# Two-layer transformer trunk with gated recurrence, latent attention and expert routing

A Trainium2 kernel in Tile, and a series of changes to it. Each change is traced through the code, then its result is given.

The kernel keeps the activations of 256 tokens in `xT` and runs a mixer and an expert stage for each of two layers. TensorE multiplies weight units split into a high and a low part, GpSimd and VectorE do elementwise work, ScalarE evaluates the activations, and SP loads the weights. PSUM is one pool of eight `bank` tiles; SBUF slots are shared by tag, and `free`, `blocked` and `issue` decide which weight section is fetched next. The gated recurrence fills `attn` first on its diagonal and then over seven levels of doubling block size, interleaved with softmax attention units and filler projections. Dependencies tracked on the tiles order the engines, and generators in `aside` spread side work over the calls of `tick`.

## The inputs

The reference program's inputs, by name, type and shape:

~~~text
x: float32 [1, 256, 1024]
c: float32 [1, 1024]
positions: int32 [1, 256]
ada_w: float32 [2, 1024, 6144]
ada_b: float32 [2, 6144]
norm1_g: float32 [2, 1024]
w_in: float32 [2, 1024, 4768]
hg_lb_logits: float32 [2, 512]
hg_norm_g: float32 [2, 512]
q_norm_g: float32 [2, 384]
w_q_up: float32 [2, 384, 768]
kv_norm_g: float32 [2, 256]
w_kv_up: float32 [2, 256, 1024]
w_br_a: float32 [2, 512, 1024]
w_br_b: float32 [2, 512, 1024]
w_out: float32 [2, 1024, 1024]
norm2_g: float32 [2, 1024]
w_router: float32 [1024, 16]
router_bias: float32 [16]
w_gate: float32 [2, 16, 1024, 512]
w_up: float32 [2, 16, 1024, 512]
w_down: float32 [2, 16, 512, 1024]
final_g: float32 [1024]
~~~

## The kernel

This version passes the check below. Parts that the changes do not touch are left out, as marked.

~~~python
from contextlib import ExitStack
import numpy as np
import concourse.bass as bass
import concourse.tile as tile
from concourse import mybir
from concourse._compat import with_exitstack
F32 = mybir.dt.float32
F32R = mybir.dt.float32r
U8 = mybir.dt.uint8
BF16 = mybir.dt.bfloat16
I32 = mybir.dt.int32
AF = mybir.ActivationFunctionType
ALU = mybir.AluOpType
AX = mybir.AxisListType
ENG = mybir.EngineType
P = 128
T = 256
NT = T // P
D = 1024
J = D // P
DEPTH = 2
EPS = 1e-6
HEADS = 4
LEVELS = (1, 2, 4, 8, 16, 32, 64)
MH = 8
NOPE = 64
ROPE = 32
DQK = NOPE + ROPE
MV = 64
QL = 384
KVL = 256
E = 16
NG = 4
CAP = 64
F = 512
FJ = F // P
IN_COLS = 4768
C_Q, C_F, C_V, C_HG, C_CQ, C_KV, C_KR, C_G = 0, 512, 1024, 1536, 2048, 2432, 2688, 2720
N_LAT = QL + KVL + ROPE
NW = 4
SEC = 8192
HALF = SEC // 2
QUART = SEC // 4
QD = D // 4
BIG = 1e30
MAGIC = 12582912.0
INV2PI = 0.15915494309189535
PI2_A, PI2_B, PI2_C = 6.28125, 0.0019350051879882812, 3.019916e-07
PI_F = 3.1415925
_VEC = [("ident", P), ("iota", CAP), ("mb", 64), ("swap", P), ("inv", 1), ("sgn", 1), ("four", 1), ("lt4", 16),
# ... lines 51 to 53 left out
_AT = {}
for _n, _w in _VEC:
    _AT[_n] = (sum(w for m, w in _VEC[:len(_AT)]), _w)
N_VEC = sum(w for _, w in _VEC)
N_MSK = P * (len(LEVELS) + 2)
SECTIONS = ("qf", "vg", "ga", "gb", "br", "out")
def _constants():
# ... lines 61 to 63 left out
    c["iota"] = np.tile(1 + np.arange(CAP), (P, 1))
# ... lines 65 to 72 left out
    c["lt4"] = np.tile((k[None, :] < k[:, None]).reshape(1, 16), (P, 1))
# ... lines 74 to 79 left out
def _rows(w, lead=0):
    *a, r, n = w.shape
    k = r // P
    w = w.reshape(*a, k, P, n)
    return np.moveaxis(w, -2, -3)
def _lay_out(v):
    parts, msk = _constants()
    def cols(a):
        a = a.reshape(-1, P)
        return a.T
# ... lines 90 to 98 left out
    def pick(*spans):
        return np.concatenate([w_in[..., a:b] for a, b in spans], axis=-1)
# ... lines 101 to 122 left out
def _ap(t, dims):
    return bass.AP(tensor=t.tensor, offset=t.offset, ap=[t.ap[0]] + [list(d) for d in dims])
@with_exitstack
def trunk(ctx: ExitStack, tc: tile.TileContext, x, pos, vec_in, msk_in, lat_in, wb, wq_in, wkv_in, ada_in, we,
# ... lines 127 to 129 left out
    one = ctx.enter_context(tc.tile_pool(name="one", bufs=1))
    wk = ctx.enter_context(tc.tile_pool(name="wk", bufs=1))
    ps = ctx.enter_context(tc.tile_pool(name="ps", bufs=8, space=bass.MemoryType.PSUM))
    uid = [0]
    def nm(s):
        uid[0] += 1
        return f"{s}_{uid[0]}"
    def bank():
        return ps.tile([P, 512], F32, tag="bank", name=nm("bank"))
    def t2(name, shape=None, dt=F32):
        return wk.tile(shape or [P, 2, T], dt, tag="t2", bufs=6, name=nm(name))
    def solo(tag, shape, dt=F32):
        return wk.tile(shape, dt, tag=tag, bufs=1, name=nm(tag))
    def mm(o, l, r, start, stop):
        pe.matmul(o, l, r, start=start, stop=stop)
    size = {t: HALF for t in ("A0", "A1", "B0", "B1", "C0", "C1", "x0", "x1")}
# ... lines 146 to 149 left out
    def fetch(key, tag, src, at=0, cuts=1):
        assert tag in free, (key, tag)
        free.discard(tag)
        n = src.shape[-1]
        t = wk.tile([P, size[tag]], F32, tag=tag, bufs=1, name=nm("_".join(map(str, key)) + tag))
        o = t if len(src.shape) == 2 else t.rearrange("p (q n) -> p q n", n=n)
        for c in range(cuts):
            c = slice(c * n // cuts, (c + 1) * n // cuts)
            nc.sync.dma_start(o[..., c], src[..., c])
        held.setdefault(key, []).append((at, t, tag))
    vec = one.tile([P, N_VEC], F32, name="vec")
    nc.sync.dma_start(vec, vec_in)
    def v_(name, i=0, n=None):
        o, w = _AT[name]
        return vec[:, o + i:o + (i + n if n else w)]
    xT = one.tile([P, J, T], F32, name="xT")
# ... lines 166 to 168 left out
    msk = one.tile([P, len(LEVELS) + 1, P], U8, name="msk")
    ident, swap = v_("ident"), v_("swap")
    first = {(i, q): wk.tile([P, HALF], F32, tag=t, bufs=1, name=f"first{i}{q}")
             for i, q, t in ((1, 0, "B1"), (0, 0, "B0"), (1, 2, "C0"), (0, 2, "x0"))}
    def first_load(h):
        for q in (h, h + 1):
            for i in (1, 0):
                nc.sync.dma_start(first[i, h][:, (q - h) * QUART:(q - h + 1) * QUART], ada_in[0, i, q])
# ... lines 177 to 183 left out
    def issue():
        while todo and not todo[0]:
            todo.pop(0)
        for n, part in enumerate(todo[:2]):
            while part:
                key = part[0]
                if key[0] == "sec":
                    tags = ("A0", "A1", "B0") if key[2] in ("lat", "qf") else ("A0", "A1")
                elif key[1] > layer[0] or n and todo[0] and (todo[0][0][0] == "moe" or todo[0][0][2] in ("lat", "qf")):
                    break
                else:
                    tags = ("B0", "B1", "C0", "C1", "x0", "x1") + (() if n and todo[0] else ("A0", "A1"))
                s = [t for t in tags if t in free and t not in blocked]
                if not s:
                    break
                part.pop(0)
                if key[0] == "sec":
                    _, l, name, h = key
                    fetch(key, s[0], lat_in[l, h] if name == "lat" else wb[l, SECTIONS.index(name), h])
                    if key == ("sec", 0, "lat", 0):
                        first_load(2)
                else:
                    _, l, p, i, h = key
                    fetch(key[:4], s[0], we[l, p, i][:, h * HALF:(h + 1) * HALF], h * HALF,
                          cuts=2 if p == E // 2 - 1 else 1)
            if part and part[0][0] == "moe":
                break
        while atodo:
            key = atodo[0]
            tags = ("r0", "r1") if len(atodo) % 2 else ("B1",)
            if not free.issuperset(tags):
                break
            for n, t in enumerate(tags):
                src = ada_in[key[1], key[2], key[3] + n:key[3] + n + 2 // len(tags)].rearrange("q p n -> p q n")
                fetch(key, t, src, n)
            atodo.pop(0)
    def early(l):
        at = HALF
        for t in ("vm", "attn", "r1"):
            free.add(t)
            fetch(("moe", l, 0, 0), t, we[l, 0, 0][:, at:at + size[t]], at)
            at += size[t]
    def take(*key):
        return held[key][0][1]
    def done(*key):
        free.update(tag for _, _, tag in held.pop(key))
        issue()
    def spent(l, p, i, upto):
        keep = []
        for at, t, tag in held["moe", l, p, i]:
            if at + t.shape[1] <= upto:
                free.add(tag)
            else:
                keep.append((at, t, tag))
        held["moe", l, p, i] = keep
        issue()
    def own(*tags):
        for t in tags:
            assert t in free, t
            blocked.add(t)
    def disown(*tags):
        blocked.difference_update(tags)
        issue()
    def section(l, name):
        def cols(k, c):
            w = take("sec", l, name, c // 512).rearrange("p (k n) -> p k n", k=J)
            return w[:, k:k + 4, c % 512:c % 512 + P]
        return cols
    def expert(l, p, i, j, q, c0):
        n = F if i < 2 else D
        o = (2 * j + q) * n + c0
        at, t, _ = max((x for x in held["moe", l, p, i] if x[0] <= o), key=lambda x: x[0])
        return t[:, o - at:o - at + 512]
    ones = one.tile([P, P], F32, name="ones")
    gp.memset(ones, 1.0)
    epsb = one.tile([P, 1], F32, name="epsb")
    gp.memset(epsb, EPS)
    onesb = one.tile([P, P], BF16, name="onesb")
    gp.memset(onesb, 1.0)
    ca = one.tile([P, J], F32, name="ca")
    ac.activation(ca, v_("c"), AF.Silu)
    mod = [one.tile([P, 6, J], F32, name=f"mod{l}") for l in range(DEPTH)]
    def ada_sum(l, s, q, w, part):
        b = bank()
        for j in range(J):
            g = 32 * (j % 4)
            pe.matmul(b[g:g + 32, :QD], ca[:, j:j + 1].to_broadcast([P, 32]), w[:, j * QD:(j + 1) * QD],
                      start=j < 4, stop=j >= 4, tile_position=(0, g))
        ac.copy(part, b[:, :QD])
        return l, s, q, part, v_("four")
    def ada_finish(l, s, q, part, col):
        b = bank()
        for j in range(2):
            mm(b[:, j:j + 1], part[:, j * P:(j + 1) * P], col, True, True)
        ve.tensor_add(mod[l][:, s, 2 * q:2 * q + 2], b[:, :2], v_("adab", (l * 6 + s) * J + 2 * q, 2))
    def ada_steps(sections, cycle, wait):
        last = []
        for _ in range(wait):
            yield
        for l, s, q in ((*a, q) for a in sections for q in (0, 2)):
            we, wo = (t[:, i * QUART:(i + 1) * QUART] for _, t, g in held["ada", l, s, q]
                      for i in range(t.shape[1] // QUART))
            acc = wk.tile([P, 2, QD], F32, tag="acc", bufs=2, name=nm("acc"))
            wj = we.rearrange("p (j n) -> p j n", j=J)
            gp.tensor_tensor(wj, wj, ca.unsqueeze(2).to_broadcast([P, J, QD]), ALU.mult)
            for k in (4, 2, 1):
                k *= QD
                gp.tensor_tensor(we[:, :k] if k > QD else acc[:, 0], we[:, :k], we[:, k:2 * k], ALU.add)
            yield
            for j in range(J):
                wj, cj, a = wo[:, j * QD:(j + 1) * QD], ca[:, j:j + 1], acc[:, 1]
                if j:
                    op = ve.scalar_tensor_tensor(a, wj, cj, a, op0=ALU.mult, op1=ALU.add)
                else:
                    op = ve.tensor_scalar(a, wj, cj, None, op0=ALU.mult)
                tc.keep_in_program_order(op)
                if j % 2:
                    yield
            for a in last:
                ada_finish(*a)
            last = [(l, s, q + i, acc[:, i], ones[:, 0:1]) for i in range(2)]
            for _ in range(cycle - 5):
                yield
            done("ada", l, s, q)
        for a in last:
            ada_finish(*a)
    def warm(col, func=AF.Sqrt):
        w = wk.tile([P, 1], F32, tag="warm", bufs=2, name=nm("warm"))
        ac.activation(w, col, func, bias=epsb, scale=0.0)
    def square_sum(b, q):
        sq = t2("sq")
        ac.activation(sq, xT[:, 2 * q:2 * q + 2, :], AF.Square)
        for i in range(2):
            mm(b[:, :T], ones, sq[:, i, :], q + i == 0, q + i == 4)
    def rstd(b):
        r = t2("rstd", [P, T])
        ac.activation(r, b[:, :T], AF.Sqrt, bias=epsb, scale=1.0 / D)
        ve.reciprocal(r, r)
        return r
    def normed(b):
        r = rstd(b)
        hs = []
        for j in range(0, J, 2):
            hs.append(t2("h"))
            ve.tensor_mul(hs[-1], xT[:, j:j + 2, :], r.unsqueeze(1).to_broadcast([P, 2, T]))
        return hs
    def split(hi, lo, src, eng=ve):
        ac.copy(hi, src)
        eng.tensor_tensor(lo, src, hi, ALU.subtract)
    lb = one.tile([P, 2, HEADS], F32, name="lb")
    oml = one.tile([P, 2, HEADS], F32, name="oml")
    tri = one.tile([P, P], BF16, name="tri")
    cosT = one.tile([P, T], F32, name="cosT")
    sinT = one.tile([P, T], F32, name="sinT")
    def tables():
# ... lines 339 to 342 left out
        for o, off, add in ((cosT, 0.25, 1.5707963267948966), (sinT, 0.0, 0.0)):
# ... lines 344 to 349 left out
            if add:
                ve.tensor_scalar(o, o, add, None, op0=ALU.add)
            ve.tensor_scalar(o, o, PI_F, -PI_F, op0=ALU.min, op1=ALU.max)
            ac.activation(o, o, AF.Sin)
        ve.tensor_scalar(sinT, sinT, v_("sgn"), None, op0=ALU.mult)
        lbt = t2("lbt", [P, 4, HEADS])
        lbe, lbm, lbs = lbt[:, 0:2], lbt[:, 2], lbt[:, 3]
        lg = v_("lbl").rearrange("p (l h) -> p l h", l=2)
        ve.tensor_max(lbm, lg[:, 0], lg[:, 1])
        for l in range(2):
            ve.tensor_sub(lbe[:, l], lg[:, l], lbm)
        ac.activation(lbe, lbe, AF.Exp)
        ve.tensor_add(lbs, lbe[:, 0], lbe[:, 1])
        ve.reciprocal(lbs, lbs)
        for l in range(2):
            ve.tensor_mul(lbe[:, l], lbe[:, l], lbs)
# ... lines 366 to 369 left out
    def masks():
        trif, mskf = t2("trif", [P, P]), solo("vm", [P, len(LEVELS) + 1, P])
        nc.sync.dma_start(trif, msk_in[:, N_MSK - P:])
        nc.sync.dma_start(mskf, msk_in[:, :N_MSK - P].rearrange("p (n t) -> p n t", t=P))
        gp.tensor_copy(tri, trif)
        gp.tensor_copy(msk, mskf)
    tables()
    b = bank()
    for q in range(4):
        square_sum(b, q)
    hs0 = normed(b)
    def first_mod(h):
        last = None
        for q in (h, h + 1):
            for i in (1, 0):
                part = wk.tile([P, QD], F32, tag="acc", bufs=2, name=nm("part"))
                part = ada_sum(0, i, q, first[i, h][:, (q - h) * QUART:(q - h + 1) * QUART], part)
                if last:
                    ada_finish(*last)
                last = part
        ada_finish(*last)
    def mixer(l, hs, after):
        own("B1", "C0", "C1", "x0", "x1")
        layer[0] = l
        issue()
        wq, wqr = solo("o9", [P, 3, MH * NOPE]), solo("attn", [P, 3, MH * ROPE])
        n = 3 * MH * NOPE
        nc.sync.dma_start(wq, wq_in[l, :, :n].rearrange("p (k n) -> p k n", k=3))
        nc.sync.dma_start(wqr, wq_in[l, :, n:].rearrange("p (k n) -> p k n", k=3))
        HG, GQ = (wk.tile([P, HALF], F32, tag=t, bufs=1, name=nm(t)) for t in ("C0", "C1"))
        fT, qs, hg, vh = (HG[:, i * 1024:(i + 1) * 1024].rearrange("p (h t) -> p h t", h=HEADS) for i in range(4))
        vhv = HG[:, 3072:4096].rearrange("p (t n) -> p t n", t=NT)
        ga = GQ[:, 0:2048].rearrange("p (j t) -> p j t", j=J)
        wkv = GQ[:, 0:2048].rearrange("p (k n) -> p k n", k=2)
        QK = GQ[:, 2048:4096].rearrange("p (a h t) -> p a h t", a=2, h=HEADS)
        nc.sync.dma_start(wkv, wkv_in[l].rearrange("p (k n) -> p k n", k=2))
        sh1, sc1, g1 = (mod[l][:, s, :] for s in (0, 1, 2))
        hh = solo("hA", [P, J, T], F32R)
        hl = solo("hB", [P, J, T], F32R)
        a = wk.tile([P, J], F32, tag="acol", bufs=2, name=nm("acol"))
        n1g = v_("n1g", l * J, J)
        def modulate(j):
            js, h = slice(j, j + 2), hs[j // 2]
            ve.scalar_tensor_tensor(a[:, js], sc1[:, js], 1.0, n1g[:, js], op0=ALU.add, op1=ALU.mult)
            for i in range(2):
                k = j + i
                ac.activation(hh[:, k, :], h[:, i, :], AF.Identity, bias=sh1[:, k:k + 1], scale=a[:, k:k + 1])
                ve.tensor_scalar(h[:, i, :], h[:, i, :], a[:, k:k + 1], sh1[:, k:k + 1], op0=ALU.mult, op1=ALU.add)
            ve.tensor_tensor(hl[:, js, :], h, hh[:, js, :], ALU.subtract)
        aside = []
        def tick():
            for g in list(aside):
                if next(g, aside) is aside:
                    aside.remove(g)
        W = solo("x1", [P, NW, 2, 4, P], F32R)
        unit = [0]
        def wunit(src):
            u = unit[0] % NW
            unit[0] += 1
            v = [W[:, u, i] for i in range(2)]
            if src.shape[1] < 4:
                v = [a.rearrange("p k n -> p (k n)").rearrange("p (k n) -> p k n", k=2) for a in v]
            if len(src.shape) == 4:
                split(*(a.rearrange("p k (d n) -> p k d n", d=4) for a in v), src)
            else:
                split(*v, src)
            tick()
            return v
        def product(w, x, k0, o, first, last):
            wh, wl = w
            for k in range(4):
                for q, (a, b) in enumerate(((wh, x[0]), (wh, x[1]), (wl, x[0]))):
                    pe.matmul(o, a[:, k, :], b[:, k0 + k, :], start=first and k == 0 and q == 0,
                              stop=last and k == 3 and q == 2)
        def dense(w, c0, x, o, ks=(0, 4), kx=0):
            for n, k in enumerate(ks):
                product(wunit(w(k, c0)), x, k - kx, o, n == 0, n == len(ks) - 1)
        def pair(w, c0, x, **kw):
            b = bank()
            for i in range(2):
                dense(w, c0 + i * P, x, b[:, i * T:(i + 1) * T], **kw)
            return b
        def gemm(lhs, rhs, n, o):
            for k in range(n):
                mm(o, lhs(k), rhs(k), k == 0, k == n - 1)
        hx = (hh, hl)
        k0 = QL + KVL
        cq = HG[:, 3072:3840].rearrange("p (b t) -> p b t", b=3)
        ckv = HG[:, 2048:2560].rearrange("p (b t) -> p b t", b=2)
        lat = [cq[:, 0, :], cq[:, 1, :], cq[:, 2, :], ckv[:, 0, :], ckv[:, 1, :]]
        bs = [bank() for _ in range(6)]
        for h in (0, 2):
            if l == 0:
                first_mod(h)
            for j in (2 * h, 2 * h + 2):
                modulate(j)
        for k in (0, 4):
            w = take("sec", l, "lat", k // 4)[:, :4 * N_LAT].rearrange("p (k n) -> p k n", k=4)
            for i in range(6):
                if i < 5:
                    src = w[:, :, i * P:(i + 1) * P]
                else:
                    src = w[:, :, k0:k0 + ROPE].unsqueeze(2).to_broadcast([P, 4, 4, ROPE])
                product(wunit(src), hx, k, bs[i][:, :T], k == 0, k == 4)
            done("sec", l, "lat", k // 4)
            if k == 0:
                atodo.extend(("ada", *a, q) for a in ada_at[l] for q in (0, 2))
                issue()
        if l == 0:
            masks()
        aside.append(ada_steps(ada_at[l], *((7, 8) if l == 0 else (9, 4))))
        for i in range(5):
            ac.copy(lat[i], bs[i][:, :T])
        kr = t2("kr")
        ac.copy(kr[:, 0, :], bs[5][:, :T])
        qkT = solo("x0", [P, 2, MH, T])
        qT, kT = qkT[:, 0], qkT[:, 1]
        def kr_rope():
            b = bank()
            mm(b[:, :T], swap, kr[:, 0, :], True, True)
            rows = slice(64, 96)
            ve.tensor_mul(kr[rows, 1, :], kr[rows, 0, :], cosT[rows])
            ve.tensor_mul(kr[rows, 0, :], b[rows, :T], sinT[rows])
            ve.tensor_add(kr[rows, 0, :], kr[rows, 0, :], kr[rows, 1, :])
            ac.copy(kT[rows], kr[rows, 0, :].unsqueeze(1).to_broadcast([32, MH, T]))
        w = section(l, "qf")
        for i in range(2):
            b = pair(w, 256 * i, hx)
            ac.activation(fT[:, 2 * i:2 * i + 2, :], b, AF.Sigmoid)
            if i == 0:
                kr_rope()
        done("sec", l, "qf", 0)
        for h in range(HEADS):
            ve.tensor_scalar(fT[:, h, :], fT[:, h, :], oml[:, l, h:h + 1], lb[:, l, h:h + 1],
                             op0=ALU.mult, op1=ALU.add)
        b = bank()
        for i in range(5):
            if i in (0, 2, 3):
                sq = t2("lsq")
                n = 1 if i == 2 else 2
                ac.activation(sq[:, :n, :], ckv if i == 3 else cq[:, i:i + n, :], AF.Square)
            mm(b[:, :T] if i < 3 else b[:, T:], ones, sq[:, i % 2 if i < 3 else i - 3, :],
               i in (0, 3), i in (2, 4))
        r = t2("lr")
        ac.activation(r[:, 0, :], b[:, :T], AF.Sqrt, bias=epsb, scale=1.0 / QL)
        ac.activation(r[:, 1, :], b[:, T:], AF.Sqrt, bias=epsb, scale=1.0 / KVL)
        ve.reciprocal(r, r)
        for i in range(5):
            gcol = v_("qng", 3 * l + i, 1) if i < 3 else v_("kvng", 2 * l + i - 3, 1)
            ve.scalar_tensor_tensor(lat[i], lat[i], gcol, r[:, i // 3, :],
                                    op0=ALU.mult, op1=ALU.mult)
        for i in range(2):
            b = pair(w, 512 + 256 * i, hx)
            ac.activation(qs[:, 2 * i:2 * i + 2, :], b, AF.Silu)
        done("sec", l, "qf", 1)
        ve.tensor_scalar(QK[:, 1], fT, -1.0, 1.0, op0=ALU.mult, op1=ALU.add)
        ve.tensor_scalar(qs, qs, P ** -0.5, None, op0=ALU.mult)
        ve.tensor_mul(QK[:, 0], qs, fT)
        rb_, sb_ = bank(), bank()
        for i in range(2):
            gemm(lambda k: wqr[:, k, i * P:(i + 1) * P], lambda k: lat[k], 3, rb_[:, i * T:(i + 1) * T])
        qr = t2("qr")
        ac.copy(qr, rb_)
        def up(wt, xs, dst):
            for i in range(2):
                b = bank()
                for h in range(2):
                    n = 2 * i + h
                    gemm(lambda k: wt[:, k, n * P:(n + 1) * P], lambda k: xs[k], len(xs), b[:, h * T:(h + 1) * T])
                for q in range(2):
                    ac.copy(dst[0:64, 4 * i + q:4 * i + q + 3:2, :],
                            b[64 * q:64 * q + 64, :].rearrange("p (h t) -> p h t", h=2))
        tick()
        up(wq, lat[:3], qT)
        tick()
        mm(sb_, swap, qr, True, True)
        ra, rbt = t2("ra"), t2("rbt")
        ve.tensor_mul(ra, qr, cosT.unsqueeze(1).to_broadcast([P, 2, T]))
        ve.tensor_mul(rbt, sb_.rearrange("p (i t) -> p i t", i=2),
                      sinT.unsqueeze(1).to_broadcast([P, 2, T]))
        for i in range(4):
            q4 = slice(32 * i, 32 * i + 32)
            gp.tensor_tensor(qT[64:96, i::4, :], ra[q4], rbt[q4], ALU.add)
        up(wkv, lat[3:], kT)
        tick()
        vmv = solo("vm", [P, NT, 512])
        for t in range(NT):
            b = bank()
            gemm(lambda k: lat[3 + k][:, t * P:(t + 1) * P], lambda k: wkv[:, k, 512:], 2, b)
            ac.copy(vmv[:, t, :], b)
        attn = solo("attn", [P, NT, HEADS, P])
        ve.memset(attn, 0.0)
        tot = [HG[:, 0:1024]]
        for n in range(6):
            tot.append(HG[:, 2048 - (1024 >> n):2048 - (1024 >> (n + 1))])
        def odd(t, n):
            m = LEVELS[n]
            return t.rearrange("p (b m) -> p b m", m=2 * m)[:, :, m:]
        def diagonal():
            for t in range(NT):
                b = bank()
                for h in range(HEADS):
                    mm(b[:, h * P:(h + 1) * P], QK[:, 1, h, t * P:(t + 1) * P], qs[:, h, t * P:(t + 1) * P],
                       True, True)
                ve.copy_predicated(attn[:, t], msk[:, 0, :].unsqueeze(1).to_broadcast([P, HEADS, P]),
                                   b.rearrange("p (h t) -> p h t", h=HEADS))
        def level_products(n):
            m = LEVELS[n]
            b = bank()
            for t in range(NT):
                for h in range(HEADS):
                    o = b[:, (t * HEADS + h) * 64:(t * HEADS + h + 1) * 64]
                    mm(o.rearrange("p (b m) -> p b m", m=m), QK[:, 1, h, t * P:(t + 1) * P],
                       odd(QK[:, 0, h, t * P:(t + 1) * P], n), True, True)
            nb = 64 // m
            mk = odd(msk[:, n + 1, :], n).unsqueeze(1).to_broadcast([P, NT * HEADS, nb, m])
            ve.copy_predicated(odd(attn.rearrange("p t h k -> p (t h k)"), n).rearrange("p (x b) m -> p x b m", b=nb),
                               mk, b.rearrange("p (x b m) -> p x b m", b=nb, m=m))
        def level_update(n):
            m = LEVELS[n]
            nb = HEADS * T // (2 * m)
            v = _ap(QK[:, 0], [[HEADS * T - m, 2], [2 * m, nb], [1, m]])
            v = bass.AP(tensor=v.tensor, offset=v.offset + m, ap=v.ap)
            f = _ap(tot[n], [[1, 2], [2, nb], [0, m]])
            ve.tensor_mul(v, v, f)
            if n < 6:
                ve.tensor_mul(tot[n + 1], tot[n][:, 0::2], tot[n][:, 1::2])
        ob = solo("o9", [P, 2, 4, T], F32R)
        scale = DQK ** -0.5
        def scores(t, hs):
            nk = (t + 1) * P
            b = bank()
            bv = b.rearrange("p (h k) -> p h k", k=nk)
            for i, h in enumerate(hs):
                mm(bv[:, i, :], qT[:96, h, t * P:(t + 1) * P], kT[:96, h, :nk], i == 0, False)
            n = len(hs)
            mm(bv[:, :, nk - 64:], ident, v_("mb").unsqueeze(1).to_broadcast([P, n, 64]), False, True)
            mx = wk.tile([P, 4], F32, tag="mx", bufs=2, name=nm("mx"))
            sm = wk.tile([P, 4], F32, tag="sm", bufs=2, name=nm("sm"))
            ve.tensor_reduce(mx[:, :n], bv, axis=AX.X, op=ALU.max)
            ve.tensor_scalar(mx[:, :n], mx[:, :n], -scale, None, op0=ALU.mult)
            p = t2("p", [P, n, nk])
            for i in range(n):
                ac.activation(p[:, i, :], bv[:, i, :], AF.Exp, bias=mx[:, i:i + 1], scale=scale,
                              accum_out=sm[:, i:i + 1])
            ve.reciprocal(sm[:, :n], sm[:, :n])
            ve.tensor_mul(p, p, sm[:, :n].unsqueeze(2).to_broadcast([P, n, nk]))
            return p
        def attend(t, hs, p):
            nk = t + 1
            b = bank()
            for i in range(len(hs)):
                for k in range(nk):
                    pe.transpose(b[:, (i * nk + k) * P:(i * nk + k + 1) * P],
                                 p[:, i, k * P:(k + 1) * P], ident)
            pt = t2("pt", [P, len(hs), nk, P])
            ac.copy(pt, b)
            yield
            b = bank()
            for i0 in range(0, len(hs), 2):
                for k in range(nk):
                    for q in range(2):
                        h = hs[i0 + q]
                        pe.matmul(b[64 * q:64 * q + 64, i0 * 64:i0 * 64 + P],
                                  vmv[:, k, h * MV:(h + 1) * MV], pt[:, i0 + q, k, :],
                                  start=(k == 0), stop=(k == nk - 1), tile_position=(0, 64 * q))
            n = len(hs) // 2
            hp = slice(hs[0] // 2, hs[0] // 2 + n)
            bv = b[:, :n * P].rearrange("p (i q) -> p i q", i=n)
            split(ob[:, 0, hp, t * P:(t + 1) * P], ob[:, 1, hp, t * P:(t + 1) * P], bv)
        def gate(w, g, i):
            b = pair(w, 256 * i, hx)
            ac.activation(g[:, 2 * i:2 * i + 2, :], b, AF.Tanh, scale=0.5)
        def fill():
            w = section(l, "vg")
            for i in range(2):
                b = pair(w, 256 * i, hx)
                ac.activation(hg[:, 2 * i:2 * i + 2, :], b, AF.Silu)
                if i:
                    done("sec", l, "vg", 0)
                yield
            w = take("sec", l, "vg", 1).rearrange("p (k n) -> p k n", k=J)
            bt = [bank() for _ in range(NT)]
            for r in range(2):
                for n in range(4):
                    wh, wl = wunit(w[:, 2 * n:2 * n + 2, r * T:(r + 1) * T])
                    for t in range(NT):
                        for k in range(2):
                            for q, (x, a) in enumerate(((hh, wh), (hh, wl), (hl, wh))):
                                pe.matmul(bt[t][:, r * T:(r + 1) * T], x[:, 2 * n + k, t * P:(t + 1) * P],
                                          a[:, k, :], start=(n == 0 and k == 0 and q == 0),
                                          stop=(n == 3 and k == 1 and q == 2))
            for t in range(NT):
                ac.copy(vhv[:, t, :], bt[t])
            done("sec", l, "vg", 1)
            yield
            w = section(l, "ga")
            for i in range(4):
                gate(w, ga, i)
                if i % 2:
                    done("sec", l, "ga", i // 2)
                yield
        filler = fill()
        units = [(0, (0, 1, 2, 3)), (0, (4, 5, 6, 7))] + [(1, (2 * i, 2 * i + 1)) for i in range(4)]
        pend = None
        diagonal()
        next(filler)
        for n in range(7):
            if pend is not None:
                a = attend(*pend)
                next(a)
            level_products(n)
            level_update(n)
            tick()
            if n < 6:
                p = scores(*units[n])
            next(filler, None)
            tick()
            if pend is not None:
                next(a, None)
            pend = (*units[n], p) if n < 6 else None
        b = bank()
        for h in range(HEADS):
            mm(b[:, h * P:(h + 1) * P], QK[:, 1, h, 0:P], QK[:, 0, h, P:T], True, True)
        cross = t2("cross", [P, HEADS, P])
        ve.tensor_copy(cross, b.rearrange("p (h t) -> p h t", h=HEADS))
        ob_ = [bank(), bank()]
        for h in range(HEADS):
            b, q = ob_[h // 2], h % 2
            hs = slice(h * P, (h + 1) * P)
            mm(b[:, q * T:q * T + P], vhv[:, 0, hs], attn[:, 0, h, :], True, True)
            mm(b[:, q * T + P:(q + 1) * T], vhv[:, 0, hs], cross[:, h, :], True, False)
            mm(b[:, q * T + P:(q + 1) * T], vhv[:, 1, hs], attn[:, 1, h, :], False, True)
        oah, oal = solo("attn", [P, 4, T], F32R), solo("vm", [P, 4, T], F32R)
        disown("x0")
        gb = GQ[:, 2048:4096].rearrange("p (j t) -> p j t", j=J)
        w = section(l, "gb")
        sqs = []
        for b in ob_:
            sqs.append(t2("osq"))
            ac.activation(sqs[-1], b, AF.Square)
        gate(w, gb, 0)
        rs = []
        for sq in sqs:
            b2 = bank()
            for q in range(2):
                mm(b2[:, q * T:(q + 1) * T], ones, sq[:, q, :], True, True)
            rs.append(t2("or"))
            ac.activation(rs[-1], b2, AF.Sqrt, bias=epsb, scale=1.0 / P)
        def chain():
            yield
            for i, b in enumerate(ob_):
                r, o = rs[i], t2("o")
# ... lines 723 to 745 left out
        for i in range(4):
            js = slice(2 * i, 2 * i + 2)
            for g, ks, o in ((gb, 4, (ob[:, 0], ob[:, 1])), (ga, 0, (oah, oal))):
                b = pair(w, 256 * i, o, ks=(ks,), kx=ks)
                ve.scalar_tensor_tensor(g[:, js, :], g[:, js, :], 1.0, b.rearrange("p (h t) -> p h t", h=2),
                                        op0=ALU.add, op1=ALU.mult)
            m = t2("m")
            eng = gp if i < 3 else ve
            eng.tensor_tensor(m, gb[:, js, :], ga[:, js, :], ALU.add)
            split(mg[0][:, js, :], mg[1][:, js, :], m, eng)
            if i % 2:
                done("sec", l, "br", i // 2)
        disown("C1")
        while aside:
            tick()
        disown("B1")
        early(l)
        hg1 = wk.tile([P, J], F32, tag="hg1", bufs=1, name=nm("hg1"))
        ve.tensor_scalar(hg1, g1, 0.5, None, op0=ALU.mult)
        w = section(l, "out")
        warm(gb[:, J - 1, 0:1])
        next(after)
        for i in range(4):
            b = pair(w, 256 * i, mg)
            for h in range(2):
                j = 2 * i + h
                ve.scalar_tensor_tensor(xT[:, j, :], b[:, h * T:(h + 1) * T], hg1[:, j:j + 1],
                                        xT[:, j, :], op0=ALU.mult, op1=ALU.add)
            if i % 2:
                done("sec", l, "out", i // 2)
            if i in (1, 2):
                next(after)
        disown("x1")
    def moe(l):
        sh2, sc2, g2 = (mod[l][:, s, :] for s in (3, 4, 5))
        acol = wk.tile([P, J], F32, tag="acol", bufs=2, name=nm("acol"))
        ve.scalar_tensor_tensor(acol, sc2, 1.0, v_("n2g", l * J, J), op0=ALU.add, op1=ALU.mult)
        small = wk.tile([P, 512], F32, tag="acc", bufs=2, name=nm("small"))
        used = [0]
        def sm(shape, name, dt=F32):
            if dt != F32:
                return wk.tile(shape, dt, tag=name, bufs=1, name=nm(name))
            n = int(np.prod(shape[1:]))
            v = small[:, used[0]:used[0] + n]
            used[0] += n
            return v.rearrange("p (a b) -> p a b", b=shape[2]) if len(shape) == 3 else v
        wr = v_("wr").rearrange("p (j e) -> p j e", j=J)
        wrs = t2("wrs", [P, 2, J, E])
        for q, c in enumerate((acol, sh2)):
            ve.tensor_tensor(wrs[:, q], wr, c.unsqueeze(2).to_broadcast([P, J, E]), ALU.mult)
        yield
        b = bank()
        for j in range(J):
            mm(b[:, :E], ones, wrs[:, 1, j, :], j == 0, j == J - 1)
        lsh = sm([P, E], "lsh")
        ve.tensor_copy(lsh, b[:, :E])
        yield
        ssq = sm([P, NT, 2], "ssq")
        rt = sm([P, NT], "rt")
        bx, lo = {}, []
        for i in range(2):
            for t in range(NT):
                if i == 0:
                    lo.append(bank())
                b = bx[t, i] = bank()
                ts = slice(t * P, (t + 1) * P)
# ... lines 812 to 824 left out
        TE = [P, NT, E]
        TG = [P, NT, NG]
# ... lines 827 to 841 left out
        def ahead(v, n, o):
            sh = [P, n, 4, 4]
            vi, vj = v.unsqueeze(3).to_broadcast(sh), v.unsqueeze(2).to_broadcast(sh)
            c = cmp[:, :32 * n].rearrange("p (n i j) -> p n i j", n=n, i=4)
            gt, eq = c[..., 0:4], c[..., 4:8]
            ve.tensor_tensor(eq, vj, vi, ALU.is_equal)
            ve.tensor_tensor(eq, eq, lt4.unsqueeze(1).to_broadcast(sh), ALU.mult)
            ve.tensor_tensor(gt, vj, vi, ALU.is_gt)
            ve.tensor_reduce(o, c, axis=AX.X, op=ALU.add)
# ... lines 851 to 888 left out
        sr = wk.tile([P, 512], F32R, tag="acc", bufs=2, name=nm("sr"))
# ... lines 890 to 897 left out
        def build_scatter(i):
            for t in range(NT):
                b = bank()
                for q in range(4):
                    mm(b[:, q * P:(q + 1) * P], oh[t][:, 4 * i + q, :], identr, True, True)
                ac.copy(St[i][:, :, t * P:(t + 1) * P], b.rearrange("p (q t) -> p q t", q=4))
        def weights(p):
            b = bank()
            for n in range(4):
                mm(b[:, :2], oh[n // 2][:, p, :], cws[:, n % 2, n // 2, 2 * p:2 * p + 2], n == 0, n == 3)
            for q in range(2):
                h = slice(64 * q, 64 * q + 64)
                ve.tensor_copy(wcol[h, p:p + 1], b[h, q:q + 1])
        def gather(p, chunks=range(4)):
            for i in chunks:
                b = bank()
                for q in range(2):
# ... lines 915 to 922 left out
                    else:
                        ve.tensor_scalar(o, bq, acol[:, j:j + 1], sh2[:, j:j + 1], op0=ALU.mult, op1=ALU.add)
        def pair_mm(x, i, p, halves=1, middle=None):
            bs = [bank() for _ in range(halves)]
            k = FJ if i == 2 else J
            for j in range(k):
                if middle and 2 * j == k:
                    middle()
                for half, b in enumerate(bs):
                    for q in range(2):
                        pe.matmul(b[64 * q:64 * q + 64, :], x(j, q), expert(l, p, i, j, q, half * 512),
                                  start=(j == 0), stop=(j == k - 1), tile_position=(0, 64 * q))
                spent(l, p, i, (j + 1) * SEC // k)
            return bs
        def scatter(p, total=None):
            for i in range(4):
                b = bank()
# ... lines 940 to 1038 left out
    def final():
        o, xg = (solo(t, [P, J, T]) for t in ("hA", "hB"))
        for j in range(J):
            ac.activation(xg[:, j, :], xT[:, j, :], AF.Copy, scale=v_("fg", j, 1))
        r = rstd(sums[-1])
        for j, eng in zip((4, 0, 2, 6), (gp, ve, ve, ve)):
            js = slice(j, j + 2)
            eng.tensor_tensor(o[:, js, :], xg[:, js, :], r.unsqueeze(1).to_broadcast([P, 2, T]), ALU.mult)
        for j in (0, 2, 4, 6):
            nc.sync.dma_start(out[:, j:j + 2, :], o[:, j:j + 2, :])
# ... lines 1049 to 1064 left out
def kernel(**inputs):
# ... lines 1066 to 1069 left out
    for name, a in _lay_out(inputs).items():
        arrays[f"in_{name}"] = a
        args.append(nc.dram_tensor(f"in_{name}", a.shape, mybir.dt.from_np(a.dtype), kind="ExternalInput").ap())
    out = nc.dram_tensor("out_x", (P, J, T), F32, kind="ExternalOutput").ap()
# ... lines 1074 to 1079 left out
~~~

## The check

Each version is built for the chip and then run in the instruction-level simulator with its race detector on. The run must end, and the outputs must be finite and agree with the reference within bounds. A version can fail by a data race (a PSUM bank conflict among them), a semaphore race, a deadlock, NaN or inf, wrong values, a read of memory that it has not written, or a refusal by the build. The simulator fills memory that was never written with NaN and refuses most reads of bytes that still belong to an earlier tile. Tile gives a tile its slot at its first write; tiles of one tag take their slots in the order in which the code first writes them, while other ready work may be reordered; a deadlock over slots is found when the kernel is built.

## Change 1, to the kernel above

~~~diff
--- before.py
+++ after.py
@@ -601,9 +601,9 @@
             b = bank()
             bv = b.rearrange("p (h k) -> p h k", k=nk)
             for i, h in enumerate(hs):
-                mm(bv[:, i, :], qT[:96, h, t * P:(t + 1) * P], kT[:96, h, :nk], i == 0, False)
+                mm(bv[:, i, :], qT[:96, h, t * P:(t + 1) * P], kT[:96, h, :nk], True, False)
+                mm(bv[:, i, nk - 64:], ident, v_("mb"), False, True)
             n = len(hs)
-            mm(bv[:, :, nk - 64:], ident, v_("mb").unsqueeze(1).to_broadcast([P, n, 64]), False, True)
             mx = wk.tile([P, 4], F32, tag="mx", bufs=2, name=nm("mx"))
             sm = wk.tile([P, 4], F32, tag="sm", bufs=2, name=nm("sm"))
             ve.tensor_reduce(mx[:, :n], bv, axis=AX.X, op=ALU.max)
@@ -672,17 +672,17 @@
         filler = fill()
         units = [(0, (0, 1, 2, 3)), (0, (4, 5, 6, 7))] + [(1, (2 * i, 2 * i + 1)) for i in range(4)]
         pend = None
-        diagonal()
+        level_products(-1)
         next(filler)
         for n in range(7):
-            if pend is not None:
-                a = attend(*pend)
-                next(a)
             level_products(n)
             level_update(n)
             tick()
             if n < 6:
                 p = scores(*units[n])
+            if pend is not None:
+                a = attend(*pend)
+                next(a)
             next(filler, None)
             tick()
             if pend is not None:
@@ -773,7 +773,7 @@
                                         xT[:, j, :], op0=ALU.mult, op1=ALU.add)
             if i % 2:
                 done("sec", l, "out", i // 2)
-            if i in (1, 2):
+            if i in (0, 2):
                 next(after)
         disown("x1")
     def moe(l):
~~~

The change gives each head in `scores` its own `start=True` matmul and mask matmul, calls `level_products(-1)` in place of `diagonal()`, starts `attend` after `scores`, and advances `after` at `i` 0 instead of 1. Two things are to be checked: whether each head's sum in `b` survives the next head's `start=True`, and whether `level_products(-1)` fills the same `attn` entries from the same operands as `diagonal()`.

In `scores`, each head issues its product with start and then its mask product with `False, True` before the next head begins. MATMULs start and complete in program order. The Trainium skill's PSUM page states that a start clears the written bits of the whole bank and leaves the data. A head's columns receive nothing after its own mask product, and that product adds because its own scores set the bits. Each sum survives.

`diagonal()` multiplies `QK[:, 1, h, t * P:(t + 1) * P]` with `qs` and writes all 128 columns per head under `msk[:, 0, :]`. With n = -1, `LEVELS[n]` is 64 and `n + 1` is 0: the mask is the same, but `odd` keeps only columns 64 to 127. The query operand is now `QK[:, 0]`, which `ve.tensor_mul(QK[:, 0], qs, fT)` made `qs` times `fT`.

Entries that only this mask selects in columns 0 to 63 keep the zero of `ve.memset(attn, 0.0)`; those in columns 64 to 127 carry an extra factor `fT`. The `vhv` products sum both into `ob_`, so the output values are wrong.

Verdict: it gives wrong values.

Result: the version gave wrong values.

~~~text
output 0 (1, 256, 1024): relative error 1.053e+00 (under 2e-2 is asked for); farthest at (0, 3, 669): 24.542022705078125 for -43.68598175048828
~~~

## Change 2, to the kernel above

~~~diff
--- before.py
+++ after.py
@@ -407,15 +407,13 @@
         hh = solo("hA", [P, J, T], F32R)
         hl = solo("hB", [P, J, T], F32R)
         a = wk.tile([P, J], F32, tag="acol", bufs=2, name=nm("acol"))
-        n1g = v_("n1g", l * J, J)
-        def modulate(j):
-            js, h = slice(j, j + 2), hs[j // 2]
-            ve.scalar_tensor_tensor(a[:, js], sc1[:, js], 1.0, n1g[:, js], op0=ALU.add, op1=ALU.mult)
+        ve.scalar_tensor_tensor(a, sc1, 1.0, v_("n1g", l * J, J), op0=ALU.add, op1=ALU.mult)
+        for j, h in zip(range(0, J, 2), hs):
             for i in range(2):
                 k = j + i
                 ac.activation(hh[:, k, :], h[:, i, :], AF.Identity, bias=sh1[:, k:k + 1], scale=a[:, k:k + 1])
                 ve.tensor_scalar(h[:, i, :], h[:, i, :], a[:, k:k + 1], sh1[:, k:k + 1], op0=ALU.mult, op1=ALU.add)
-            ve.tensor_tensor(hl[:, js, :], h, hh[:, js, :], ALU.subtract)
+            ve.tensor_tensor(hl[:, j:j + 2, :], h, hh[:, j:j + 2, :], ALU.subtract)
         aside = []
         def tick():
             for g in list(aside):
@@ -458,11 +456,6 @@
         ckv = HG[:, 2048:2560].rearrange("p (b t) -> p b t", b=2)
         lat = [cq[:, 0, :], cq[:, 1, :], cq[:, 2, :], ckv[:, 0, :], ckv[:, 1, :]]
         bs = [bank() for _ in range(6)]
-        for h in (0, 2):
-            if l == 0:
-                first_mod(h)
-            for j in (2 * h, 2 * h + 2):
-                modulate(j)
         for k in (0, 4):
             w = take("sec", l, "lat", k // 4)[:, :4 * N_LAT].rearrange("p (k n) -> p k n", k=4)
             for i in range(6):
~~~

The change replaces the per-pair function `modulate` with one full-width computation of `a` and an inline loop over `hs`, and removes the loop that called `first_mod` and `modulate`. Two things are to be checked: whether the slots of the `first` tiles pass safely to later tiles of their tags, and whether `mod[0]` is written before layer 0 reads `sc1` and `sh1` from it.

Each `first` tile is `[P, HALF]` and is filled by two DMAs of `QUART` columns in `first_load`. Its readers were the `ada_sum` matmuls called by `first_mod`; without that call only the DMA writes access it. A tile is released when all its accessors are done, so `HG` on tag `C0` or `qkT` on tag `x0` waits for those writes. The slots pass on safely.

`sh1` and `sc1` are slices 0 and 1 of `mod[l]`. `ada_finish` writes them through `ve.tensor_add(mod[l][:, s, 2 * q:2 * q + 2], ...`. For layer 0, `first_mod` called it with s = 1 and 0 and q = 0 to 3, which covered all eight columns of both slices. The other caller, `ada_steps`, joins `aside` only after the latent loop.

In layer 0, `ve.scalar_tensor_tensor(a, sc1, 1.0, v_("n1g", l * J, J), op0=ALU.add, op1=ALU.mult)` stands before that loop. It reads eight columns of `mod[0]` that nothing has written, and the simulator refuses that read. On a chip the scale would come from leftover bytes.

Verdict: it reads memory that it has not written, or goes out of bounds.

Result: the version read memory that it had not written, or went out of bounds.

~~~text
RuntimeError: Attempt to read data for sbuf tensor mod0_87 (id: 18) accessed memory that's uninitialized
~~~

## Change 3, to the kernel above

~~~diff
--- before.py
+++ after.py
@@ -458,12 +458,11 @@
         ckv = HG[:, 2048:2560].rearrange("p (b t) -> p b t", b=2)
         lat = [cq[:, 0, :], cq[:, 1, :], cq[:, 2, :], ckv[:, 0, :], ckv[:, 1, :]]
         bs = [bank() for _ in range(6)]
-        for h in (0, 2):
+        for k in (0, 4):
             if l == 0:
-                first_mod(h)
-            for j in (2 * h, 2 * h + 2):
+                first_mod(k // 2)
+            for j in (k, k + 2):
                 modulate(j)
-        for k in (0, 4):
             w = take("sec", l, "lat", k // 4)[:, :4 * N_LAT].rearrange("p (k n) -> p k n", k=4)
             for i in range(6):
                 if i < 5:
@@ -564,7 +563,7 @@
             tot.append(HG[:, 2048 - (1024 >> n):2048 - (1024 >> (n + 1))])
         def odd(t, n):
             m = LEVELS[n]
-            return t.rearrange("p (b m) -> p b m", m=2 * m)[:, :, m:]
+            return t.rearrange("... (b m) -> ... b m", m=2 * m)[..., m:]
         def diagonal():
             for t in range(NT):
                 b = bank()
@@ -573,18 +572,27 @@
                        True, True)
                 ve.copy_predicated(attn[:, t], msk[:, 0, :].unsqueeze(1).to_broadcast([P, HEADS, P]),
                                    b.rearrange("p (h t) -> p h t", h=HEADS))
+        packs = []
         def level_products(n):
-            m = LEVELS[n]
-            b = bank()
+            m, nb = LEVELS[n], 64 // LEVELS[n]
+            if n % 2 == 0:
+                packs[:] = [t2("pack", [P, HEADS, 2, 64]) for _ in range(NT)]
             for t in range(NT):
+                ac.copy(packs[t][:, :, n % 2, :].rearrange("p h (b m) -> p h b m", m=m),
+                        odd(QK[:, 0, :, t * P:(t + 1) * P], n))
+            if n % 2 == 0 and n < 6:
+                return
+            ns = [n] if n == 6 else [n - 1, n]
+            for t in range(NT):
+                b = bank()
+                bv = b.rearrange("p (h i k) -> p h i k", h=HEADS, i=2)[:, :, :len(ns), :]
                 for h in range(HEADS):
-                    o = b[:, (t * HEADS + h) * 64:(t * HEADS + h + 1) * 64]
-                    mm(o.rearrange("p (b m) -> p b m", m=m), QK[:, 1, h, t * P:(t + 1) * P],
-                       odd(QK[:, 0, h, t * P:(t + 1) * P], n), True, True)
-            nb = 64 // m
-            mk = odd(msk[:, n + 1, :], n).unsqueeze(1).to_broadcast([P, NT * HEADS, nb, m])
-            ve.copy_predicated(odd(attn.rearrange("p t h k -> p (t h k)"), n).rearrange("p (x b) m -> p x b m", b=nb),
-                               mk, b.rearrange("p (x b m) -> p x b m", b=nb, m=m))
+                    mm(bv[:, h], QK[:, 1, h, t * P:(t + 1) * P], packs[t][:, h, :len(ns), :], True, True)
+                for i, k in enumerate(ns):
+                    m, nb = LEVELS[k], 64 // LEVELS[k]
+                    ve.copy_predicated(odd(attn[:, t], k),
+                                       odd(msk[:, k + 1, :], k).unsqueeze(1).to_broadcast([P, HEADS, nb, m]),
+                                       bv[:, :, i, :].rearrange("p h (b m) -> p h b m", m=m))
         def level_update(n):
             m = LEVELS[n]
             nb = HEADS * T // (2 * m)
~~~

The change moves `first_mod` and `modulate` into the latent loop over `k`, generalises `odd`, and makes `level_products` copy queries into `packs` and multiply two levels together on odd `n`. Two things are to be checked: whether `QK[:, 1]` still holds the keys each level needs when its deferred matmul runs, and whether the `t2` slots suffice while `packs` stay live between calls.

On even n below 6, `level_products` copies the odd query blocks into `packs` and returns. Their matmul runs in the next call with `ns` = `[n - 1, n]`. In between, the loop runs `level_update(n)`. Its view `v` starts at offset m with an outer step of `HEADS * T - m` and count 2, so its second half starts at `HEADS * T`: the even blocks of `QK[:, 1]`. `ve.tensor_mul(v, v, f)` multiplies those keys by `tot[n]` of the odd block that follows.

The packed queries predate that update, but the keys are read after it. At n = 0, m is 1 and `tot[0]` is `fT`. Query s+1 already carries `fT` at s+1 from `QK[:, 0]`, and the updated key s brings the same factor again. Levels 2 and 4 likewise gain the product over the whole odd block as an extra factor; levels 1, 3, 5 and 6 multiply before their own update.

Tag `t2` has six slots. Two packs, a `p` with its `pt`, and the next `p` make five, so slots suffice. The levels' wrong products enter `attn` and the output.

Verdict: it gives wrong values.

Result: the version gave wrong values.

~~~text
output 0 (1, 256, 1024): relative error 5.068e-01 (under 2e-2 is asked for); farthest at (0, 244, 584): -49.793182373046875 for 4.046672344207764
~~~

## Change 4, to the kernel above

~~~diff
--- before.py
+++ after.py
@@ -458,12 +458,11 @@
         ckv = HG[:, 2048:2560].rearrange("p (b t) -> p b t", b=2)
         lat = [cq[:, 0, :], cq[:, 1, :], cq[:, 2, :], ckv[:, 0, :], ckv[:, 1, :]]
         bs = [bank() for _ in range(6)]
-        for h in (0, 2):
+        for k in (0, 4):
             if l == 0:
-                first_mod(h)
-            for j in (2 * h, 2 * h + 2):
+                first_mod(k // 2)
+            for j in (k, k + 2):
                 modulate(j)
-        for k in (0, 4):
             w = take("sec", l, "lat", k // 4)[:, :4 * N_LAT].rearrange("p (k n) -> p k n", k=4)
             for i in range(6):
                 if i < 5:
~~~

The change merges the loop that calls `first_mod` and `modulate` into the latent loop over `k`, so the second half is modulated after the first half's products. Two things are to be checked: whether the `bank` slots suffice for `first_mod(2)` while all six `bs` accumulations are open, and whether `hh` and `hl` hold every column that `product` reads at each `k`.

Tag `bank` has `bufs=8`, and a tile takes its slot at its first write. `first_mod(0)` comes before any write to `bs`. The products of k = 0 then take six slots and leave two for the four `ada_sum` and four `ada_finish` banks of `first_mod(2)`. An `ada_sum` bank is free after `ac.copy(part, b[:, :QD])`, an `ada_finish` bank after its `ve.tensor_add`. The third `part` needs the first one's `acc` slot, which the earlier written `ada_finish` gives back. No step waits on `bs`, so two slots keep turning over. Each tile is 512 fp32, one whole 2 KiB bank, so these starts clear no bits of `bs`. The `first` tiles that `first_mod(2)` reads sit on tags `C0` and `x0`, which stay blocked, and `HG` and `qkT` are first written there after the loop.

`product` reads `b[:, k0 + k, :]`: columns 0 to 3 in the first pass, 4 to 7 in the second. `modulate(0)` and `modulate(2)` write columns 0 to 3 of `hh` and `hl`, and `modulate(4)` and `modulate(6)` write 4 to 7, each ahead of its pass. In layer 0 `ada_finish` fills the matching columns of `mod` with q = 0, 1 and then q = 2, 3, so every operand is written before it is read.

Verdict: it passes the check.

Result: the version passed the check.
